# A change to a kernel

A Trainium2 kernel in raw Bass. Each change is traced through the code before it is run; then its result is given, and at the end why.

## The inputs

From the reference program:

~~~python
D_MODEL = 1024
BATCH = 1
SEQ = 1024
DEPTH = 1
DEC_BATCH = 8
DEC_SEQ = 4
PAST_LEN = 2048
PAGE_SIZE = 128
HEAD_DIM = 64
N_HEADS = 8
N_KV_HEADS = 2
GROUP = N_HEADS // N_KV_HEADS
ATTN_WIDTH = N_HEADS * HEAD_DIM
KV_WIDTH = N_KV_HEADS * HEAD_DIM
CMP_BLOCK = 64
CMP_HIDDEN = 128
SEL_BLOCK = CMP_BLOCK
N_SEL = 16
WINDOW = 512
WIN_QBLOCK = 128
SEL_QBLOCK = 64
ROT_DIM = HEAD_DIM // 4
ROPE_THETA = 500000.0
RNN_WIDTH = D_MODEL - ATTN_WIDTH
RNN_BLOCKS = 8
RNN_BLOCK_W = RNN_WIDTH // RNN_BLOCKS
CONV_W = 4
LRU_C = 8.0
D_FF = ((8 * D_MODEL + 3 * 256 - 1) // (3 * 256)) * 256
IN_COLS = 2 * RNN_WIDTH + ATTN_WIDTH + 6 * KV_WIDTH + 3 * N_HEADS
ATTN_SCALE = HEAD_DIM ** -0.5
EPS = 1e-6
NEG_INF = -1e30
FORCE_SCORE = 1e4
kernel_name = 'hymba_rglru_nsa_adaln_step'
~~~

The reference program's inputs, by name, type and shape:

~~~text
x_prompt: float32 [1, 1024, 1024]
x_sample: float32 [8, 4, 1024]
cache_cmp_kv: float32 [1, 160, 128, 2, 2, 64]
cache_sel_kv: float32 [1, 160, 128, 2, 2, 64]
state_win_kv: float32 [1, 8, 512, 2, 2, 64]
state_conv: float32 [1, 8, 3, 512]
state_lru_h: float32 [1, 8, 512]
page_table: int32 [8, 16]
c_prompt: float32 [1, 1024]
c_sample: float32 [8, 1024]
ln1_g: float32 [1, 1024]
ln2_g: float32 [1, 1024]
w_ada: float32 [1, 1024, 6144]
b_ada: float32 [1, 6144]
w_in: float32 [1, 1024, 2328]
conv_w: float32 [1, 4, 512]
conv_b: float32 [1, 512]
lru_wa: float32 [1, 8, 64, 64]
lru_ba: float32 [1, 512]
lru_wx: float32 [1, 8, 64, 64]
lru_bx: float32 [1, 512]
lru_lambda: float32 [1, 512]
cmp_pe: float32 [1, 2, 64, 64]
cmp_w1: float32 [1, 2, 64, 64, 128]
cmp_w2: float32 [1, 2, 128, 64]
gn_rnn: float32 [1, 512]
gn_attn: float32 [1, 512]
w_out: float32 [1, 1024, 1024]
w_gate: float32 [1, 1024, 2816]
w_up: float32 [1, 1024, 2816]
w_down: float32 [1, 2816, 1024]
final_g: float32 [1024]
~~~

## The kernel

This version passes the check below. Parts that the changes do not touch are left out, as marked.

~~~python
import math
from contextlib import ExitStack
import numpy as np
import concourse.bass as bass
from concourse import mybir
F32 = mybir.dt.float32
F32R = mybir.dt.float32r
I32 = mybir.dt.int32
ALU = mybir.AluOpType
ACT = mybir.ActivationFunctionType
AX = mybir.AxisListType.X
ds = bass.ds
P = 128
D_MODEL = 1024
SEQ = 1024
DEC_BATCH = 8
DEC_SEQ = 4
# ... lines 18 to 20 left out
HEAD_DIM = 64
N_HEADS = 8
N_KV = 2
GROUP = N_HEADS // N_KV
ATTN_WIDTH = N_HEADS * HEAD_DIM
# ... lines 26 to 44 left out
TILES = SEQ // P
NG = 3
GR = ROWS // NG
KR = RNN_WIDTH // P
KA = ATTN_WIDTH // P
KF = D_FF // P
COND = 1 + DEC_BATCH
KV_COLS = 6 * KV_WIDTH
# ... lines 53 to 57 left out
SG = DEC_BATCH // 4
BT = DEC_BATCH // SG
QR = N_KV * DEC_SEQ * GROUP
# ... lines 61 to 64 left out
ROWF = L_CHUNK * 2 * KV_WIDTH
NFREE = N_SEL - 3
NCAND = NBS - 2
# ... lines 68 to 76 left out
class Steps:
    def __init__(self, eng, sem):
        self.eng, self.sem, self.base, self.n = eng, sem, 0, 0
    def done(self, ins):
        ins.then_inc(self.sem, 1)
        self.n += 1
    def fence(self):
        self.eng.wait_ge(self.sem, self.base + self.n)
    def then(self, ins):
        self.done(ins)
        self.fence()
    def enter(self, i, per):
        self.start, self.per = self.base + self.n, per
        self.base, self.n = self.start + i * per, 0
    def leave(self, trips):
        assert self.n == self.per, (self.n, self.per)
        self.base, self.n = self.start + trips * self.per, 0
# ... lines 94 to 170 left out
def load_and_condition(k, xT, x_nat, w, f_nat, mods, vec, state, cT, ident, ones, eps, page_rows, page_parts, ahead):
    nc, ps, d = k.nc, k.ps, k.dram
    (ident_loaded, vec_loaded, cond_loaded, state_loaded, x_loaded0, x_loaded1, x_loaded2, x_loaded3, x_loaded4, w_loaded0, w_loaded1,
     w_loaded2, w_loaded3, cond_ready, small_turned, small_copied, x_turned, x_copied_v, x_copied_a, mods_summed, mods_copied,
     mods_turned, consts_set, sq_clear, x_squared, x_rooted, x_rated, x_scaled, pages_loaded, pages_ready, stepped) = k.sems(
# ... lines 176 to 185 left out
    with ExitStack() as st:
# ... lines 187 to 198 left out
        def _(sp):
# ... lines 200 to 209 left out
        def _(pool):
# ... lines 211 to 213 left out
            for name, (a, b) in VEC.items():
                src = d[name]
                while len(src.shape) > 1:
                    src = src.rearrange("a b -> (a b)") if len(src.shape) == 2 else src.rearrange("a b c -> (a b c)")
                pool.dma_start(vec_nat[a:b, :], src.rearrange("(r n) -> r n", n=P)).then_inc(vec_loaded, 16)
# ... lines 219 to 223 left out
        def _(pe):
# ... lines 225 to 261 left out
        def _(act):
# ... lines 263 to 289 left out
        def _(dve):
# ... lines 291 to 349 left out
def project_and_recur(k, load, n_blocks, first, h_hi, h_f, h_lo, hT, w_hi, w_lo, x_nat, streams, set1, wa, w_ada, f_nat, tables, vec, state, mods,
# ... lines 351 to 354 left out
    (hi_done, lo_done, used, gain_ready, tail_turned, tail_scaled, rows_turned, rows_v, rows_a, x_hi_done, x_lo_done, x_lo_pool, taken0,
     taken1, stepped) = k.sems(" ".join("s2_" + n for n in (
# ... lines 357 to 362 left out
    raw, loaded, taken, ada_loaded = first.raw, first.loaded, [taken0, taken1], [ada_loaded0, ada_loaded1]
# ... lines 364 to 376 left out
    z_in, z_gate, qT = streams[:, 0:KR], streams[:, KR:2 * KR], streams[:, 2 * KR:]
# ... lines 378 to 386 left out
    with ExitStack() as st:
# ... lines 388 to 394 left out
        def _(sp):
# ... lines 396 to 434 left out
        def _(pe):
# ... lines 436 to 483 left out
            for n in range(2, n_blocks):
# ... lines 485 to 487 left out
                if h == 0 and n >= 4:
                    pe.wait_ge(taken[p], n // 4)
# ... lines 490 to 509 left out
        def _(act):
# ... lines 511 to 515 left out
            def sigmoid(c, g):
                act.wait_ge(gated, 6 * c + g + 1)
                a, b = groups[g % NG]
                dst, bias = (i_of, "lru_bx") if g // NG else (r_of, "lru_ba")
                act.activation(dst[c % 2][:, a:b], ps[6][:, 0:GR], ACT.Sigmoid, bias=V[bias][:, c:c + 1]).then_inc(gate_taken, 1)
# ... lines 521 to 532 left out
            for n in range(1, n_blocks):
# ... lines 534 to 540 left out
                if s == 0 and 0 <= b < KR:
                    act.wait_ge(taken[b % 2], b // 2 + 3)
# ... lines 543 to 561 left out
        def _(pool):
# ... lines 563 to 571 left out
        def _(dve):
# ... lines 573 to 576 left out
            def take(n):
# ... lines 578 to 581 left out
                r.then_inc(taken[p], 1)
# ... lines 583 to 612 left out
            def history(c):
                dve.wait_ge(taken[c % 2], c // 2 + 1)
# ... lines 615 to 668 left out
            dve.tensor_tensor(tail, tail, bcast(shifts(slice(0, KD))[:, :, 1:COND], 3, DEC_SEQ), ALU.add).then_inc(tail_scaled, 1)
# ... lines 670 to 714 left out
            dve.wait_ge(taken[0], n_blocks // 4)
            dve.wait_ge(taken[1], n_blocks // 4 - 1)
def keys_and_values(k, tabs_loaded, last_stored, rot, rot_loaded, w, w_loaded, w1, w1_loaded, qtmp, z_sq, z_rstd, hT, qT, qR, z_gate, gn_rnn, kvn, kT, gates, k_new, v_new, gate_rows, ident, ones, eps,
# ... lines 718 to 723 left out
    HN = NAT_COLS // 2
    T9 = TILES + 1
    with ExitStack() as st:
# ... lines 727 to 740 left out
        def _(sp):
# ... lines 742 to 757 left out
            for b in range(DEC_BATCH):
                sp.dma_start(d["new_win_sample"][0, b].rearrange("s c h d -> s (c h d)")[WINDOW - DEC_SEQ:WINDOW, :],
                             kvn[b * DEC_SEQ:(b + 1) * DEC_SEQ, TILES, 2 * W2:3 * W2]).then_inc(kv_stored, 16)
        @block.tensor
        def _(pe):
# ... lines 763 to 773 left out
            for t in range(T9):
# ... lines 775 to 787 left out
                if t in Z_AFTER:
                    g = Z_AFTER[t]
                    pe.wait_ge(turned_taken, KA * NG)
# ... lines 791 to 807 left out
        def _(pool):
# ... lines 809 to 828 left out
        def _(act):
            for t in range(T9):
# ... lines 831 to 837 left out
                dst, src = gates[0:n, t, :], bank[0:n, KV_COLS - HN:HN]
                if t == TILES:
                    dst = dst.rearrange("p (k g x) -> p k g x", k=N_KV, x=3)
                    src = src.rearrange("p (x k g) -> p k g x", k=N_KV, x=3)
                act.activation(dst, src, ACT.Sigmoid).then_inc(gates_ready, 1)
# ... lines 843 to 852 left out
            for h in range(N_KV):
                act.dma_start(scratch[h], gates[0:RS, TILES, h * 3 * GROUP:(h + 1) * 3 * GROUP]).then_inc(scratch_stored, 16)
        @block.vector
        def _(dve):
# ... lines 857 to 926 left out
def compress(k, w1, w1_loaded, ck_s, cv_s, ck_p, cv_p, ident, page_rows, space, cmp_stored):
# ... lines 928 to 944 left out
    with ExitStack() as st:
        rows = [[space[:, (2 * g + p) * ROWF:(2 * g + p + 1) * ROWF] for p in range(2)] for g in range(SG)]
# ... lines 947 to 966 left out
        def _(sp):
            for j in range(N_KV):
# ... lines 969 to 971 left out
                sp.dma_start(w2k[:, j, j * HEAD_DIM:(j + 1) * HEAD_DIM], d["cmp_w2"][0, 0]).then_inc(w2_loaded, 16)
# ... lines 973 to 987 left out
        def _(pool):
# ... lines 989 to 1000 left out
        def _(pe):
# ... lines 1002 to 1005 left out
            with pe.Fori(0, TRIPS) as i:
                for p in range(2):
                    def turn(v):
                        at = p * STEPS + v
                        src, n = source(v, p)
# ... lines 1011 to 1048 left out
            for h in range(N_KV):
                m = pe.matmul(ps[7][0:NBP, h * HEAD_DIM:(h + 1) * HEAD_DIM], lhsT=hid_p[:, 1, h * NPB:h * NPB + NBP], rhs=w2v[:, :],
                              start=True, stop=True)
            m.then_inc(out_summed, 1)
            for b in range(DEC_BATCH):
                g, r = b // BT, (b % BT) * NBS
                for h in range(N_KV):
                    m = pe.matmul(ps[g][0:NBS, (b % BT) * KV_WIDTH + h * HEAD_DIM:(b % BT) * KV_WIDTH + (h + 1) * HEAD_DIM],
                                  lhsT=hid[:, 1, g, h * P + r:h * P + r + NBS], rhs=w2v[:, :], start=True, stop=True)
                if b % BT == BT - 1:
                    m.then_inc(out_summed, 1)
        def copy_turn(eng, copy, copied, e, i, p, v):
            at = p * STEPS + v
            n = counts[turn_of(v)[0]]
            eng.wait_ge(turned, i * (2 * STEPS) + at + 1)
            eng.wait_ge(multiplied, i * (2 * STEPS) + at - 1 + AHEAD)
            for h in range(N_KV):
                copy(zt[at % 2][e * HEAD_DIM:(e + 1) * HEAD_DIM, :, h * n:(h + 1) * n],
                     ps[4 + 2 * (at % 2) + e][h * HEAD_DIM:(h + 1) * HEAD_DIM, 0:2 * n].rearrange("p (c n) -> p c n", c=2)
                     ).then_inc(copied, 1)
        @block.scalar
        def _(act):
# ... lines 1071 to 1075 left out
            for c in range(2):
                for g in range(SG + 1):
                    dst = hid[:, c, g, :] if g < SG else hid_p[:, c, :]
                    act.activation(dst, sums(g, c), ACT.Gelu_apprx_tanh, bias=bias[:, c:c + 1]
                                   ).then_inc(hid_ready, 1)
        @block.vector
        def _(dve):
# ... lines 1083 to 1090 left out
            dve.wait_ge(out_summed, 1)
# ... lines 1092 to 1094 left out
            for g in range(SG):
                dve.wait_ge(out_summed, g + 2)
                dve.tensor_copy(cv_s[:, g * BT:(g + 1) * BT, :], ps[g][0:NBS, :].rearrange("p (b n) -> p b n", b=BT)
                                ).then_inc(out_taken, 1)
            dve.wait_ge(out_taken, 5)
def window_views(win_space, score_space):
    at = PAST_LEN + RS + WINDOW + RS + 2 * 4 * P
    return (win_space[:, 0:BT * WP * 2 * KV_WIDTH].rearrange("p (b t n) -> p b t n", b=BT, t=WP), score_space[:, at:at + WP * P])
def load_window(sp, d, g, wkv, win_loaded):
    for b in range(BT):
        sp.dma_start(wkv[:, b, :, :], d["state_win_kv"][0, g * BT + b].rearrange("(p t) c h d -> p t (c h d)", p=P)
                     ).then_inc(win_loaded, 16)
def prompt_attention(k, q_plain, q_rot, qT, qR, kvn, kT, gates, ck_p, cv_p, attnT, attn_sum, ident, ones, kv_stored, scratch_stored,
# ... lines 1108 to 1117 stand in the diff
    N = len(order)
    PER = N // KA
    tiles_of = [list(range(t + 1)) if br == 1 else list(range(max(0, t - WT), t + 1)) for _, t, br, _ in order]
    place = [u % 2 * 1024 + (0 if len(x) <= 4 else 512 - len(x) * P // 2) for u, x in enumerate(tiles_of)]
    second = [len(x) > 4 for x in tiles_of]
    upto = [sum(second[:u + 1]) for u in range(N)]
    HQ = SEQ // 2
    DONE = N + 4
    CMP_AT, SHIFT_AT, EXP_AT, PROBS_AT, TURN_AT, COPY_AT = 3, 4, 4, 6, 9, 10
    FIRST_HALF_AT = PER // 2 + 3
    SECOND_HALF_AT = 3
    with ExitStack() as st:
        diag_b, tail_b, ident_b = [sb(nc, st, n, [P, P], mybir.dt.bfloat16) for n in ("diag_b", "tail_b", "ident_b")]
        at = 0
# ... lines 1132 to 1137 left out
        probs = [take_space(SEQ), take_space(SEQ)]
        acc = take_space(SEQ)
        diag, tail = probs[0][:, 0:P], probs[0][:, P:2 * P]
        flat_kT = kT[:, :, :].rearrange("p a n -> p (a n)")
        pT = [flat_kT[:, p * SEQ:(p + 1) * SEQ].rearrange("p (j n) -> p j n", j=TILES) for p in range(2)] + [
            kvn[:, 0:TILES, p * P:(p + 1) * P] for p in range(2)]
        own = [slice(h * HEAD_DIM, (h + 1) * HEAD_DIM) for h in range(N_KV)]
        KS = [sb(nc, st, f"k_halves{h}", [P, 2, SEQ], F32R) for h in range(N_KV)]
        QD = [sb(nc, st, f"q_doubled{h}", [P, SEQ], F32R) for h in range(N_KV)]
        QL = [sb(nc, st, f"q_lo{h}", [P, SEQ], F32R) for h in range(N_KV)]
        ck_pair = sb(nc, st, "ck_pair", [P, N_KV, NBP])
        nmax = sb(nc, st, "neg_max", [P, 4])
        den = sb(nc, st, "den", [P, 4])
        coef = sb(nc, st, "coef", [P, 4])
        gsel = [sb(nc, st, f"gate_pair{p}", [P, TILES, 3, N_KV]) for p in range(2)]
        cs = sb(nc, st, "cmp_probs", [P, TILES, N_KV, NBP])
        cst = sb(nc, st, "cmp_stat", [P, 2, TILES, N_KV])
# ... lines 1155 to 1160 stand in the diff
        def _(sp):
            sp.dma_start(diag[:, :], d["mask_diag"]).then_inc(masks_loaded, 16)
            sp.dma_start(tail[:, :], d["mask_tail"]).then_inc(masks_loaded, 16)
            sp.dma_start(space[:, 0:TILES * NBP], d["mask_cmp"]).then_inc(masks_loaded, 16)
            sp.wait_ge(v_clear, 1)
            for x in range(4):
                for h in range(N_KV):
                    r = x * N_KV * NBP + h * NBP
                    sp.dma_start(vx[r:r + NBP, x, h * HEAD_DIM:(h + 1) * HEAD_DIM], cv_p[:, h * HEAD_DIM:(h + 1) * HEAD_DIM]
                                 ).then_inc(v_spread, 16)
            sp.wait_ge(scratch_stored, 16 * N_KV)
            for g in range(SG):
                for b in range(BT):
                    for h in range(N_KV):
                        r0, row = b * QR + h * DEC_SEQ * GROUP, (g * BT + b) * DEC_SEQ
                        sp.dma_start(gate_rows[r0:r0 + DEC_SEQ * GROUP, g, :],
                                     d["gate_scratch"][h, row:row + DEC_SEQ, :].rearrange("s (g x) -> (s g) x", x=3)
                                     ).then_inc(gates_loaded, 16)
            sp.wait_ge(q_lo_done, 2 * N_KV * KA)
            sp.wait_ge(cmp_scored, KA)
            sp.wait_ge(queries_spread, 2 + 2 * DEC_BATCH * N_KV)
            wkv, mask_win = window_views(win_space, score_space)
            load_window(sp, d, 0, wkv, win_loaded)
            sp.dma_start(mask_win, d["mask_win"]).then_inc(mask_win_loaded, 16)
            sp.wait_ge(kv_stored, 16 * (4 + DEC_BATCH))
# ... lines 1186 to 1222 stand in the diff
                if i:
                    pe.wait_ge(cmp_copied, i)
                if i >= 2:
                    pe.wait_ge(copied1, upto[(i - 1) * PER - 1])
                for t in range(TILES):
                    m = pe.matmul(ps[5][:, t * N_KV * NBP:(t + 1) * N_KV * NBP], lhsT=qT[:, i, t * P:(t + 1) * P],
                                  rhs=ck_pair[:, :, :].rearrange("p h n -> p (h n)"), start=True, stop=True)
                m.then_inc(cmp_scored, 1)
            def compress_turn(i):
                pe.wait_ge(cmp_probs, i + 1)
                flat = cs[:, :, :, :].rearrange("p t h n -> p (t h n)")
                for j in range(2):
                    m = pe.transpose(ps[5][:, j * P:(j + 1) * P], flat[:, j * P:(j + 1) * P], ident[:, :])
                m.then_inc(cmp_turned, 1)
            def qk(n):
                i, t, br, h = order[n]
                if n % PER in (0, PER // 2):
                    need = 2 * N_KV * i + N_KV * (1 + (n % PER) // (PER // 2))
                    pe.wait_ge(q_doubled, need)
                    pe.wait_ge(q_lo_done, need)
                if n >= 2:
                    pe.wait_ge(probs_ready, n - 1)
                k0, w, at = tiles_of[n][0] * P, len(tiles_of[n]) * P, place[n]
                tile = slice(t * P, (t + 1) * P)
                masks = {w - P: diag_b}
                if br == 2 and t >= WT:
                    masks[0] = tail_b
                for a, b in ([(0, max(w, 2 * P))] if w <= 512 else [(0, w // 2), (w // 2, w)]):
                    held = [(x, m) for x, m in masks.items() if a <= x < b]
                    keys = slice(k0 + a, k0 + b)
                    pe.matmul(psum[:, at + a:at + b], lhsT=QD[h][:, tile], rhs=KS[h][:, br - 1, keys],
                              start=True, stop=False, skip_group_check=True)
                    m = pe.matmul(psum[:, at + a:at + b], lhsT=QL[h][:, tile], rhs=KS[h][:, br - 1, keys],
                                  start=False, stop=not held, skip_group_check=True)
                    for x, mask in held:
                        m = pe.matmul(psum[:, at + x:at + x + P], lhsT=ident_b[:, :], rhs=mask[:, :],
# ... lines 1259 to 1265 stand in the diff
                for j in range(min(w, 4)):
                    m = pe.transpose(ps[4][:, j * P:(j + 1) * P], probs[n % 2][:, j * P:(j + 1) * P], ident[:, :])
                m.then_inc(turned0, 1)
                if second[n]:
                    if upto[n] >= 2:
                        pe.wait_ge(copied1, upto[n] - 1)
                    pe.wait_ge(cmp_copied, min(trip_of(n)[0] + 2, KA))
                    for j in range(4, w):
                        m = pe.transpose(ps[5][:, (j - 4) * P:(j - 3) * P], probs[n % 2][:, j * P:(j + 1) * P], ident[:, :])
                    m.then_inc(turned1, 1)
            def weighted(v):
                i, t, br, _ = order[2 * v]
                bank = ps[6 + t % 2]
                if br == 1:
                    if v >= 4:
                        pe.wait_ge(taken, (v // 2 - 1) * N_KV)
                    pe.wait_ge(cmp_copied, i + 1)
                    pe.matmul(bank[:, 0:P], lhsT=vx[:, t % 4, :], rhs=cT[i % 2][:, t // 4, :], start=True, stop=False, skip_group_check=True)
                pe.wait_ge(copied0, 2 * v + 2)
                if second[2 * v + 1]:
                    pe.wait_ge(copied1, upto[2 * v + 1])
                tiles = tiles_of[2 * v]
                for j, kt in enumerate(tiles):
                    for h in range(N_KV):
                        col = 2 * KV_WIDTH * br + KV_WIDTH + h * HEAD_DIM
                        m = pe.matmul(bank[own[h], 0:P], lhsT=kvn[:, kt, col:col + HEAD_DIM], rhs=pT[(2 * v + h) % 4][:, j, :],
                                      start=False, stop=(br == 2 and j == len(tiles) - 1), skip_group_check=True)
                m.then_inc(out_summed, 1)
# ... lines 1294 to 1300 left out
            for n in range(2, DONE):
                i, u = trip_of(n)
                if n < N:
                    qk(n)
                if 0 <= n - 2 < N:
                    turn(n - 2)
                if i + 1 < KA:
# ... lines 1308 to 1313 left out
            for t in range(TILES):
                pe.wait_ge(squared, t + 1)
                m = pe.matmul(ps[4][:, 2 * t:2 * t + 2], lhsT=acc[:, t * P:(t + 1) * P], rhs=ones[:, 0:2], start=True, stop=True)
            m.then_inc(rows_summed, 1)
        @block.scalar
        def _(act):
            def double(i, half):
                cols = slice(half * HQ, (half + 1) * HQ)
                for h in range(N_KV):
                    act.wait_ge(q_hi_done, (i * 2 + half) * N_KV + h + 1)
                    act.activation(QD[h][own[1 - h], cols], QD[h][own[h], cols].bitcast(F32), ACT.Copy).then_inc(q_doubled, 1)
            def exp(n):
                act.wait_ge(max_ready, n + 1)
                if n >= 2:
                    act.wait_ge(turned0, n - 1)
                    if second[n - 2]:
# ... lines 1330 to 1336 stand in the diff
                act.wait_ge(turned0, n + 1)
                if n >= 4:
                    act.wait_ge(out_summed, (n - 4) // 2 + 1)
                w = min(len(tiles_of[n]), 4)
                act.activation(pT[n % 4][:, 0:w, :], ps[4][:, 0:w * P].rearrange("p (j n) -> p j n", j=w), ACT.Copy).then_inc(copied0, 1)
            def take(v):
                i, t, _, _ = order[2 * v]
                act.wait_ge(out_summed, v + 1)
                for h in range(N_KV):
                    head = i + h * GROUP
                    act.activation(attnT[own[head % 2], head // 2, t * P:(t + 1) * P], ps[6 + t % 2][own[h], 0:P], ACT.Copy
                                   ).then_inc(taken, 1)
            def compress_exp(i):
                act.wait_ge(cmp_shifted, i + 1)
                act.activation(cs[:, :, :, :], cs[:, :, :, :], ACT.Exp).then_inc(cmp_exp, 1)
# ... lines 1352 to 1356 left out
            for n in range(DONE + 1):
                i, u = trip_of(n)
                if 0 <= n - 2 < N:
                    copy(n - 2)
                if n < N:
                    exp(n)
                if n < N and u == EXP_AT and i + 1 < KA:
                    compress_exp(i + 1)
                if n < N and u == FIRST_HALF_AT and i + 1 < KA:
                    double(i + 1, 0)
                if n < N and u == SECOND_HALF_AT and i:
                    double(i, 1)
                if n % 2 == 1 and n >= 5 and order[n - 5][2] == 2:
                    take((n - 5) // 2)
        @block.vector
        def _(dve):
            s = Steps(dve, stepped)
            def stage(i, half):
                cols = slice(half * HQ, (half + 1) * HQ)
                at = (i * 2 + half) * N_KV
                if i:
                    dve.wait_ge(scored, (i - 1) * PER + (half + 1) * PER // 2)
                for h in range(N_KV):
                    dve.tensor_scalar(QD[h][own[h], cols], qR[own[h], i, cols], SCALE, None, ALU.mult).then_inc(q_hi_done, 1)
                for h in range(N_KV):
                    dve.wait_ge(q_hi_done, at + h + 1)
                    dve.scalar_tensor_tensor(QL[h][own[h], cols], qR[own[h], i, cols], SCALE, QD[h][own[h], cols].bitcast(F32),
                                             ALU.mult, ALU.subtract).then_inc(q_lo_done, 1)
            def pick_gates(i):
                for h in range(N_KV):
                    s.done(dve.tensor_copy(gsel[i % 2][:, :, :, h], gates[:, 0:TILES, :].rearrange("p t (b h) -> p t b h", b=3)[
                        :, :, :, i + h * GROUP]))
                s.fence()
            def compress_shift(i):
                dve.wait_ge(cmp_scored, i + 1)
# ... lines 1392 to 1395 left out
                dve.tensor_tensor(cs[:, :, :, :], cs[:, :, :, :], bcast(cst[:, 0, :, :], 3, NBP), ALU.subtract
                                  ).then_inc(cmp_shifted, 1)
            def compress_weigh(i):
                dve.wait_ge(cmp_exp, i + 1)
# ... lines 1400 to 1402 left out
                s.then(dve.tensor_tensor(cst[:, 1, :, :], cst[:, 1, :, :], gsel[i % 2][:, :, 0, :], ALU.mult))
                dve.tensor_tensor(cs[:, :, :, :], cs[:, :, :, :], bcast(cst[:, 1, :, :], 3, NBP), ALU.mult
                                  ).then_inc(cmp_probs, 1)
            def compress_copy(i):
                dve.wait_ge(cmp_turned, i + 1)
                if i >= 2:
                    dve.wait_ge(out_summed, (i - 1) * PER // 2)
                dve.tensor_copy(cT[i % 2][:, :, :], ps[5][:, 0:2 * P].rearrange("p (a n) -> p a n", a=2)).then_inc(cmp_copied, 1)
            def top(n):
                dve.wait_ge(scored, n + 1)
                if n >= 4:
                    dve.wait_ge(probs_ready, n - 3)
                w = len(tiles_of[n]) * P
                dve.tensor_reduce(nmax[:, n % 4:n % 4 + 1], psum[:, place[n]:place[n] + w], AX, ALU.max,
                                  negate=True).then_inc(max_ready, 1)
            def copy(n):
                if second[n]:
                    dve.wait_ge(turned1, upto[n])
                    if n >= 4:
                        dve.wait_ge(out_summed, (n - 4) // 2 + 1)
                    w = len(tiles_of[n])
                    dve.tensor_copy(pT[n % 4][:, 4:w, :], ps[5][:, 0:(w - 4) * P].rearrange("p (j n) -> p j n", j=w - 4)
                                    ).then_inc(copied1, 1)
            def weigh(n):
                i, t, br, h = order[n]
# ... lines 1428 to 1436 stand in the diff
                s.done(dve.tensor_scalar(ck_pair[own[h], h, :], ck_p[own[h], :], SCALE, None, ALU.mult))
            s.fence()
            dve.wait_ge(masks_loaded, 48)
            for dst, src in ((diag_b, diag), (tail_b, tail), (ident_b, ident)):
                dve.tensor_copy(dst[:, :], src[:, :]).then_inc(masks_cast, 1)
            stage(0, 0)
            for h in range(N_KV):
                dve.wait_ge(k_hi_done, h + 1)
                split_lo(dve, KS[h][own[1 - h], :, :], kT[own[h], :, 0:SEQ], KS[h][own[h], :, :]).then_inc(k_lo_done, 1)
            compress_shift(0)
            pick_gates(0)
            compress_weigh(0)
# ... lines 1449 to 1452 left out
            for n in range(1, DONE):
                i, u = trip_of(n)
                if n - 1 < N:
                    weigh(n - 1)
                if n < N:
                    top(n)
                if 0 <= n - 2 < N:
                    copy(n - 2)
                if i + 1 < KA:
# ... lines 1462 to 1470 left out
                if 0 < i < KA and u == SECOND_HALF_AT:
# ... lines 1472 to 1475 left out
def return_rows(sp, d, g, out, attn, out_stored, out_back):
    sp.dma_start(d["attn_scratch"][g].rearrange("b r n -> (b r) n"), out).then_inc(out_stored, 16)
    sp.wait_ge(out_stored, 16 * (g + 1))
    for b in range(BT):
        for h in range(N_KV):
            src = d["attn_scratch"][g, b, h * DEC_SEQ * GROUP:(h + 1) * DEC_SEQ * GROUP,
                                    h * HEAD_DIM:(h + 1) * HEAD_DIM].rearrange("(s q) n -> s q n", q=GROUP)
            row = (g * BT + b) * DEC_SEQ
            sp.dma_start(attn[row:row + DEC_SEQ, TILES, h * GROUP * HEAD_DIM:(h + 1) * GROUP * HEAD_DIM].rearrange(
                "s (q n) -> s q n", q=GROUP), src).then_inc(out_back, 16)
def sample_attention(k, q_plain, q_rot, k_new, v_new, gate_rows, ck_s, cv_s, page_parts, attn, ident, eps, space, win_space,
                     score_space, gates_loaded, out_stored, out_back, first_loaded, win_loaded, mask_win_loaded, attn_sum, rate_rows):
    nc, ps, d = k.nc, k.ps, k.dram
    (masks_loaded, earlier_loaded, consts_set, misc_summed, misc_taken, k_turned, k_copied_v, k_copied_a, k_used,
     chunk_taken, exp_ready, exp_done, cmp_norm, probs_scaled, p_turned, p_copied_v, p_copied_a, p_used, kv_used, opened, out_done,
     out_taken, attn_rooted, stepped, act_stepped, *kv_loaded) = k.sems(" ".join("s7_" + n for n in (
         "masks_loaded earlier_loaded consts_set misc_summed misc_taken k_turned k_copied_v k_copied_a k_used "
         "chunk_taken exp_ready exp_done cmp_norm probs_scaled p_turned p_copied_v p_copied_a p_used kv_used opened out_done "
         "out_taken attn_rooted stepped act_stepped kv_loaded0 kv_loaded1 kv_loaded2 kv_loaded3").split()))
    NS, NW = PAST_LEN + RS, WINDOW + RS
    CH = 5
    UN = CH * BT
    TURNS = [("cmp", 0, 0, False), ("win", 0, 4, False), ("win", 4, 1, True)] + [
# ... lines 1499 to 1505 left out
    with ExitStack() as st:
        kv = sb(nc, st, "past_kv", [P, BT, TP, 2 * KV_WIDTH])
# ... lines 1508 to 1519 left out
        square = NCAND * NCAND
        earlier = space[:, 0:square].rearrange("p (a b) -> p a b", a=NCAND)
        ranks = space[:, square:3 * square].rearrange("p (x a b) -> p x a b", x=2, a=NCAND)
        same = space[:, 3 * square:3 * square + P]
# ... lines 1524 to 1535 left out
        def copied(eng, count_v, count_a, n, base):
            eng.wait_ge(count_a if n % 2 else count_v, base + n // 2 + 1)
        @block.sync
        def _(sp):
            sp.dma_start(mask_new[:, :, :].rearrange("p g n -> p (g n)"), d["mask_new"]).then_inc(masks_loaded, 16)
            sp.dma_start(same, d["same_query"]).then_inc(masks_loaded, 16)
            sp.dma_start(space[:, 0:square], d["earlier"]).then_inc(earlier_loaded, 16)
# ... lines 1543 to 1554 left out
        def _(pool):
            pool.memset(zero[:, :], 0.0).then_inc(consts_set, 1)
            for g in range(SG):
                for b in range(BT):
                    n = g * BT + b
                    if g:
                        pool.wait_ge(kv_used, n - BT + 1)
# ... lines 1562 to 1566 left out
        def _(pe):
            pe.wait_ge(consts_set, 1)
            pe.wait_ge(mask_win_loaded, 16)
            for g in range(SG):
# ... lines 1571 to 1581 left out
                def turn_k(w):
# ... lines 1583 to 1586 left out
                    if w == 0:
                        pe.wait_ge(win_loaded, 16 * BT * (g + 1))
                    if c == 1:
                        pe.wait_ge(kv_loaded[b], 16 * (g + 1))
                    src = wkv if c == 0 else kv
# ... lines 1592 to 1595 left out
                def score(w):
# ... lines 1597 to 1606 left out
                    rows = slice(b * QR, (b + 1) * QR)
                    pe.matmul(ps[BANK[c]][rows, :], lhsT=q_rot[:, g * BT + b, rows], rhs=kTs[n % 4], start=True, stop=True,
                              skip_group_check=True).then_inc(k_used, 1)
                def turn_p(j):
                    br, tile, count, new = TURNS[j]
# ... lines 1612 to 1623 left out
                def pv(j):
                    br, tile, count, new = TURNS[j]
# ... lines 1626 to 1639 left out
                def pv_past():
                    for i in range(TP):
                        for b in range(BT):
                            rows = slice(b * QR, (b + 1) * QR)
# ... lines 1644 to 1686 left out
        def copy_k(eng, copy, count, g, w):
            n = g * UN + w
            eng.wait_ge(k_turned, n + 1)
            if n >= 4:
                eng.wait_ge(k_used, n - 3)
            copy(kTs[n % 4], ps[2 + n % 2]).then_inc(count, 1)
        def copy_p(eng, copy, count, g, j):
            n = g * NT + j
            br, tile, c, new = TURNS[j]
            eng.wait_ge(p_turned, n + 1)
            if j in SLOTTED and g * NU + SLOTTED.index(j) >= 2:
                eng.wait_ge(p_used, g * NU + SLOTTED.index(j) - 1)
# ... lines 1699 to 1705 left out
        def _(act):
# ... lines 1707 to 1727 left out
        def _(dve):
# ... lines 1729 to 1732 left out
            for g in range(SG):
# ... lines 1734 to 1740 left out
                def weight(j, gate, rows, dst):
                    s.then(dve.reciprocal(stat[:, j, 2:3], stat[:, j, 1:2]))
                    if j == 0:
                        dve.tensor_scalar(cmp_[:, :], cmp_[:, :], stat[:, j, 2:3], None, ALU.mult).then_inc(cmp_norm, 1)
                        dve.wait_ge(cmp_norm, g + 1)
                        dve.tensor_scalar(dst, rows, gate_rows[:, g, gate:gate + 1], None, ALU.mult).then_inc(probs_scaled, 1)
                    else:
                        s.then(dve.tensor_tensor(stat[:, j, 2:3], stat[:, j, 2:3], gate_rows[:, g, gate:gate + 1], ALU.mult))
                        dve.tensor_scalar(dst, rows, stat[:, j, 2:3], None, ALU.mult).then_inc(probs_scaled, 1)
                def take_chunk(c):
                    dve.wait_ge(k_used, g * UN + (BT if c == 0 else UN - 2 * (CH - 1) + 2 * c))
# ... lines 1752 to 1793 left out
                if g:
                    dve.wait_ge(kv_used, BT * g)
# ... lines 1796 to 1839 left out
def trunk(k, attnT, rate_rows, s_base, h_base, first_base, first_raw, loaded0, sample_out, out_stored, out_back, streams_flat, h_flat, attn, z_gate, xT, mods, vec, ident, ones, eps,
# ... lines 1841 to 1845 left out
    (attn_squared, attn_rooted, gain_loaded, attn_scaled, rates_spread, rows_scaled, z_hi_done, z_lo_done, attn_turned, m_hi_done, m_lo_done, x_mid, x_out,
     mid_acc, n3_summed, n3_rooted, n3_rated, h_scaled, h_ready, h_hi_done, h_lo_done, pad_clear, out_acc,
     last_squared, last_acc, x_gained, n4_summed, n4_rooted, n4_rated, y_turned, y_taken_a, y_taken_v, y_stored0, y_stored1, tail_stored,
     stepped, act_stepped, pool_stepped) = k.sems(" ".join("s10_" + n for n in (
# ... lines 1850 to 1866 left out
    with ExitStack() as st:
# ... lines 1868 to 1874 left out
        sq = sb(nc, st, "ff_sq", [P, GR])
# ... lines 1876 to 1888 left out
        at = 2 * KR * ROWS + KD * GR
# ... lines 1890 to 1904 left out
        def _(sp):
# ... lines 1906 to 1929 left out
            for j in range(YT):
                n, parts = rows_out(d, NG - 1, j)
                for h, taken in ((0, y_taken_a), (1, y_taken_v)):
                    sp.wait_ge(taken, (NG - 1) * YT + j + 1)
                    for a, b, dst in parts:
                        sp.dma_start(dst[:, h * 512:(h + 1) * 512], y[j][a:b, h * 512:(h + 1) * 512]).then_inc(tail_stored, 16)
# ... lines 1936 to 1940 left out
        def _(pe):
# ... lines 1942 to 2064 left out
        def _(act):
# ... lines 2066 to 2071 left out
            def part(p):
# ... lines 2073 to 2079 left out
                dst, src = part_views(p, m_hi)
                split_hi(act, dst, src).then_inc(m_hi_done, 1)
# ... lines 2082 to 2099 left out
            def take_out(g, j, bank, steps):
                n = min(P, GR - j * P)
                act.wait_ge(y_turned, steps)
# ... lines 2103 to 2191 left out
        def _(dve):
# ... lines 2193 to 2197 left out
            def part(p):
                dve.wait_ge(m_hi_done, p + 1)
                dst, src = part_views(p, m_lo)
                split_lo(dve, dst, src, part_views(p, m_hi)[0]).then_inc(m_lo_done, 1)
            def scale(g):
                dve.wait_ge(rates_spread, 1)
                a, b = g * GR, min(SEQ, (g + 1) * GR)
                for x, y in ((a, min(b, 512)), (max(a, 512), b)):
                    if x < y:
                        for c in range(KA):
                            rows = attnT[:, c, x:y]
# ... lines 2209 to 2246 left out
            def take_out(g, j, bank, steps):
                n = min(P, GR - j * P)
                dve.wait_ge(y_turned, steps)
# ... lines 2250 to 2358 left out
        def _(pool):
            s = Steps(pool, pool_stepped)
            def sum_squares(x_of, acc, ready, n0, done):
                for c in range(KD):
# ... lines 2363 to 2366 left out
                    else:
                        s.then(pool.tensor_tensor(sq[:, :], x, x, ALU.mult))
                        r = pool.tensor_tensor(acc, acc, sq[:, :], ALU.add)
                        if c == KD - 1:
                            s.fence()
                            r.then_inc(done, 1)
                        else:
                            s.then(r)
            def scale_rows(g):
# ... lines 2376 to 2378 left out
                for c in range(KD):
# ... lines 2380 to 2383 left out
                    if x2 < GR:
                        s.done(r)
                        rows = h[:, x2:GR].rearrange("p (b s) -> p b s", b=DEC_BATCH)
# ... lines 2387 to 2403 left out
            pool.dma_start(d["new_win_sample"][0].rearrange("b s c h d -> b s (c h d)")[:, 0:WINDOW - DEC_SEQ, :],
                           d["state_win_kv"][0].rearrange("b s c h d -> b s (c h d)")[:, DEC_SEQ:, :]).then_inc(win_copied, 16)
            for g in range(NG):
                if g + 1 < NG:
                    scale_rows(g + 1)
                if g:
                    for j in range(YT):
# ... lines 2411 to 2414 left out
                        for a, b, dst in parts:
                            pool.dma_start(dst, y[buf][a:b, :]).then_inc(y_stored[buf], 16)
                    pool.wait_ge(n4_summed, g)
                acc = acc_out[:, 0:GR]
# ... lines 2419 to 2435 left out
def hymba_step(nc, dram):
    with ExitStack() as outer:
# ... lines 2438 to 2450 left out
        dram["attn_scratch"] = nc.dram_tensor("attn_scratch", (SG, BT, QR, KV_WIDTH), F32, kind="Internal").ap()
# ... lines 2452 to 2460 left out
        z_in, z_gate, qT = streams[:, 0:KR], streams[:, KR:2 * KR], streams[:, 2 * KR:]
        qR, merged = z_in, streams[:, KR:]
        samp = ExitStack()
        q_plain = sb(nc, samp, "q_plain", [P, DEC_BATCH, P])
        q_rot = sb(nc, samp, "q_rot", [P, DEC_BATCH, P])
# ... lines 2466 to 2476 left out
        attnT = attn[:, 0:TILES, :].rearrange("p t n -> p (t n)").rearrange("p (c r) -> p c r", c=KA)
# ... lines 2478 to 2579 left out
~~~

## The check

Each version is built for the chip and then run in the instruction-level simulator with its race detector on. The run must end, and the outputs must be finite and agree with the reference within bounds. A version can fail by a data race, a semaphore race, a deadlock, NaN or inf, wrong values, a read of memory that it has not written, or a refusal by the build. The simulator fills memory that was never written with NaN and refuses most reads of bytes that still belong to an earlier tile. The race detector takes semaphore waits and drains, with what follows from them, as order. Queue order serves between TensorE's matmuls and transposes, except in the row-tile case below; on another engine it does not order a compute instruction's write after an earlier compute instruction's read, whatever the distance. It also counts as data races, when nothing orders them, two engines on one PSUM bank and 32-partition quadrant, reads included; two matmuls from different row tiles of one tiling mode into one bank and quadrant; and two Pool instructions in which different Q7 cores both read or both write the same 16 partitions, the cores being counted from each operand's start partition. A wait on an engine's compute instruction covers its earlier compute instructions. Most reads of SBUF or PSUM bytes last written under another tensor's name are refused, padding included.

## Change 1, to the kernel above

~~~diff
--- before.py
+++ after.py
@@ -1108,10 +1108,10 @@
                      gate_rows, gates_loaded, space, win_space, score_space, win_loaded, mask_win_loaded):
     nc, ps, psum, d = k.nc, k.ps, k.psum, k.dram
     (masks_loaded, masks_cast, k_hi_done, k_lo_done, q_hi_done, q_doubled, q_lo_done, gates_picked, v_clear, v_spread, scored, max_ready,
-     probs_ready, scaled, turned0, turned1, copied0, copied1, out_summed, taken, stepped, cmp_scored, cmp_shifted, cmp_exp, cmp_probs,
+     probs_ready, scaled_v, scaled_p, coef_ready, turned0, turned1, copied0, copied1, out_summed, taken, stepped, cmp_scored, cmp_shifted, cmp_exp, cmp_probs,
      cmp_turned, cmp_copied, queries_spread, squared, rows_summed, sums_taken, pool_stepped) = k.sems(" ".join("s6_" + n for n in (
          "masks_loaded masks_cast k_hi_done k_lo_done q_hi_done q_doubled q_lo_done gates_picked v_clear v_spread scored max_ready "
-         "probs_ready scaled turned0 turned1 copied0 copied1 out_summed taken stepped cmp_scored cmp_shifted cmp_exp cmp_probs "
+         "probs_ready scaled_v scaled_p coef_ready turned0 turned1 copied0 copied1 out_summed taken stepped cmp_scored cmp_shifted cmp_exp cmp_probs "
          "cmp_turned cmp_copied queries_spread squared rows_summed sums_taken pool_stepped").split()))
     WT = WINDOW // P
     order = [(i, t, br, h) for i in range(KA) for t in range(TILES) for br in (1, 2) for h in range(N_KV)]
@@ -1155,6 +1155,9 @@
         cT = [sb(nc, st, f"cmp_turned{p}", [P, 2, P]) for p in range(2)]
         sq = sb(nc, st, "row_squares", [P, P])
         block = st.enter_context(nc.Block())
+        def wait_scaled(eng, n):
+            _, _, br, h = order[n]
+            eng.wait_ge(scaled_v if br == 1 else scaled_p, n // 4 * 2 + h + 1)
         def trip_of(n):
             return n // PER, n % PER
         @block.sync
@@ -1186,37 +1189,52 @@
         @block.gpsimd
         def _(pool):
             pool.memset(vx, 0.0).then_inc(v_clear, 1)
-            s = Steps(pool, queries_spread)
-            s.done(pool.memset(q_plain[:, :, :], 0.0))
-            s.then(pool.memset(q_rot[:, :, :], 0.0))
-            for b in range(BT):
-                for h in range(N_KV):
-                    part = slice(h * HEAD_DIM, (h + 1) * HEAD_DIM)
-                    c0 = b * QR + h * DEC_SEQ * GROUP
-                    for dst, src in ((q_plain, qT), (q_rot, qR)):
-                        for g in range(SG):
-                            row = SEQ + (g * BT + b) * DEC_SEQ
-                            s.done(pool.tensor_copy(
-                                dst[part, g * BT + b, c0:c0 + DEC_SEQ * GROUP].rearrange("p (s g) -> p s g", g=GROUP),
-                                src[part, :, row:row + DEC_SEQ].rearrange("p g s -> p s g")))
-            s.fence()
+            def spread():
+                s = Steps(pool, queries_spread)
+                s.done(pool.memset(q_plain[:, :, :], 0.0))
+                s.then(pool.memset(q_rot[:, :, :], 0.0))
+                for b in range(BT):
+                    for h in range(N_KV):
+                        part = slice(h * HEAD_DIM, (h + 1) * HEAD_DIM)
+                        c0 = b * QR + h * DEC_SEQ * GROUP
+                        for dst, src in ((q_plain, qT), (q_rot, qR)):
+                            for g in range(SG):
+                                row = SEQ + (g * BT + b) * DEC_SEQ
+                                s.done(pool.tensor_copy(
+                                    dst[part, g * BT + b, c0:c0 + DEC_SEQ * GROUP].rearrange("p (s g) -> p s g", g=GROUP),
+                                    src[part, :, row:row + DEC_SEQ].rearrange("p g s -> p s g")))
+                                yield
+                s.fence()
             s = Steps(pool, pool_stepped)
-            for i in (1, KA - 1):
-                for t in range(TILES):
-                    pool.wait_ge(taken, (i * TILES + t + 1) * N_KV)
-                    rows = slice(t * P, (t + 1) * P)
-                    for n, c in enumerate((i // 2, 2 + i // 2)):
-                        x = attnT[:, c, rows]
-                        if i == 1 and n == 0:
-                            s.then(pool.tensor_tensor(acc[:, rows], x, x, ALU.mult))
-                            continue
-                        s.then(pool.tensor_tensor(sq[:, :], x, x, ALU.mult))
-                        r = pool.tensor_tensor(acc[:, rows], acc[:, rows], sq[:, :], ALU.add)
-                        if i == KA - 1 and n:
-                            r.then_inc(squared, 1)
-                            pool.wait_ge(squared, t + 1)
-                        else:
-                            s.then(r)
+            def square(tile):
+                i, t = tile // TILES, tile % TILES
+                pool.wait_ge(taken, (tile + 1) * N_KV)
+                rows = slice(t * P, (t + 1) * P)
+                for n, c in enumerate((i // 2, 2 + i // 2)):
+                    x = attnT[:, c, rows]
+                    if i == 1 and n == 0:
+                        s.then(pool.tensor_tensor(acc[:, rows], x, x, ALU.mult))
+                        continue
+                    s.then(pool.tensor_tensor(sq[:, :], x, x, ALU.mult))
+                    r = pool.tensor_tensor(acc[:, rows], acc[:, rows], sq[:, :], ALU.add)
+                    if i == KA - 1 and n:
+                        r.then_inc(squared, 1)
+                        pool.wait_ge(squared, t + 1)
+                    else:
+                        s.then(r)
+            steps = spread()
+            for n in range(N + 12):
+                if n < N and order[n][2] == 2:
+                    w, j = len(tiles_of[n]) * P, slice(n % 4, n % 4 + 1)
+                    pool.wait_ge(coef_ready, n // 4 * 2 + order[n][3] + 1)
+                    pool.tensor_scalar(probs[n % 2][:, 0:w], probs[n % 2][:, 0:w], coef[:, j], None, ALU.mult).then_inc(scaled_p, 1)
+                if n >= 10 and n % 4 == 2 and (n - 10) // 4 // TILES in (1, KA - 1):
+                    square((n - 10) // 4)
+                if n < PER:
+                    next(steps, None)
+            for _ in steps:
+                pass
+            pool.wait_ge(scaled_p, N // 2)
         @block.tensor
         def _(pe):
             def compress_scores(i):
@@ -1259,7 +1277,7 @@
                                       start=False, stop=(x, mask) == held[-1], skip_group_check=True)
                 m.then_inc(scored, 1)
             def turn(n):
-                pe.wait_ge(scaled, n + 1)
+                wait_scaled(pe, n)
                 w = len(tiles_of[n])
                 if n >= 1:
                     pe.wait_ge(copied0, n)
@@ -1330,7 +1348,7 @@
                         act.wait_ge(turned1, upto[n - 2])
                 w = len(tiles_of[n]) * P
                 if n >= 4:
-                    act.wait_ge(scaled, n - 3)
+                    wait_scaled(act, n - 4)
                 act.activation(probs[n % 2][:, 0:w], psum[:, place[n]:place[n] + w], ACT.Exp,
                                bias=nmax[:, n % 4:n % 4 + 1], accum_out=den[:, n % 4:n % 4 + 1]).then_inc(probs_ready, 1)
             def copy(n):
@@ -1428,9 +1446,16 @@
                 j = slice(n % 4, n % 4 + 1)
                 w = len(tiles_of[n]) * P
                 dve.wait_ge(probs_ready, n + 1)
+                if br == 2 and n >= 4:
+                    wait_scaled(dve, n - 4)
                 s.then(dve.reciprocal(coef[:, j], den[:, j]))
-                s.then(dve.tensor_tensor(coef[:, j], coef[:, j], gsel[i % 2][:, t, br, h:h + 1], ALU.mult))
-                dve.tensor_scalar(probs[n % 2][:, 0:w], probs[n % 2][:, 0:w], coef[:, j], None, ALU.mult).then_inc(scaled, 1)
+                r = dve.tensor_tensor(coef[:, j], coef[:, j], gsel[i % 2][:, t, br, h:h + 1], ALU.mult)
+                if br == 2:
+                    r.then_inc(coef_ready, 1)
+                else:
+                    s.then(r)
+                if br == 1:
+                    dve.tensor_scalar(probs[n % 2][:, 0:w], probs[n % 2][:, 0:w], coef[:, j], None, ALU.mult).then_inc(scaled_v, 1)
             s.then(dve.memset(ck_pair[:, :, :], 0.0))
             for h in range(N_KV):
                 s.done(dve.memset(QL[h][own[1 - h], :].bitcast(F32), 0.0))
~~~

### Trace

1. The hunks in order.
- Semaphore list: `scaled` gives way to `scaled_v`, `scaled_p`, `coef_ready`, two more in all.
- New `wait_scaled(eng, n)`: waits on `scaled_v` (br 1) or `scaled_p` (br 2) at `n // 4 * 2 + h + 1`.
- Pool: the query spread becomes a generator, the squares become `square(tile)`, and a loop to `N + 12` adds an in-place `tensor_scalar` on `probs[n % 2]` with pointer scalar `coef[:, j]`.
- PE `turn`: `wait_scaled(pe, n)`.
- ACT `exp`: `wait_scaled(act, n - 4)`.
- DVE `weigh`: for br 2 a new wait, the increment of `coef_ready`, and no scaling.

2. Numbers. KA = 4, TILES = 8, N = 4·8·2·2 = 128, PER = 32. In `order`, n % 4 = 0, 1 are br 1 (h = 0, 1) and n % 4 = 2, 3 are br 2. SG = 2, BT = 4, WT = 4.

3. Counts. `scaled_v` is raised by DVE alone, at n = 0, 1, 4, 5: values 1, 2, 3, 4; the formula gives 1, 2, 3, 4. `scaled_p` is raised by Pool alone, at n = 2, 3, 6, 7: values 1 to 4, the formula the same; n = 127 gives 31·2 + 2 = 64 = N // 2, the closing wait. `coef_ready` is raised by DVE alone at br 2, and the Pool wait uses the same expression. Each semaphore has one producer queue, so each value names one instruction.

4. Can Pool read `coef` or `probs` early? Pool scale(n) waits `coef_ready`, raised on `dve.tensor_tensor(coef[:, j], ...)`, which follows `dve.wait_ge(probs_ready, n + 1)`. Both the coefficient and exp(n) are complete. The bytes of `probs` are written by exp(n) under the same view. Both operands are SBUF and start at partition 0; the Trainium skill page "GPSIMD Engine Reference" bars only PSUM operands and has core k on partitions 16k to 16k+15. The dtype of `space` and the builder's treatment of a Pool pointer scalar are not printed.

5. Can `probs[n % 2]` be overwritten early? exp(n + 2) waits `turned0 >= n + 1` (and `turned1` when `second[n]`); turn(n) stands behind `wait_scaled(pe, n)`. For n = 2: exp(4) needs `turned0 >= 3`, turn(2), which needs `scaled_p >= 1`. DVE's scale(4) on `probs[0]` follows exp(4), so it is also behind Pool's scale(2).

6. Slots of `coef` and `den`. Slots 2 and 3 belong to br 2. weigh(6) rewrites slot 2 after `wait_scaled(dve, 2)`, `scaled_p >= 1`, so Pool has finished reading. exp(6) rewrites `den` slot 2 after `wait_scaled(act, 2)`, which follows `coef_ready >= 1` and the fenced reciprocal of weigh(2). Slots 0 and 1 keep the old all-DVE chain: weigh(4) waits exp(4), which waits `scaled_v >= 1`. The unfenced br 2 multiply is followed on DVE by `top`, `copy` and weigh(n + 1), none of which touches slot j. DVE writes slot 3 while Pool reads slot 2: other bytes.

7. The multiply that reads `gsel[i % 2]` lost its fence for br 2. Can `pick_gates(i + 2)` overwrite it unordered? The last reader of trip 0 is weigh(31). weigh(32) is br 1 and runs `s.then(dve.reciprocal(...))`, a wait on a later DVE instruction that covers earlier ones. The call of `pick_gates` in the loop is left out; it is unchanged and stands under `i + 1 < KA`, for an overwrite in trip i ≥ 1. At n = 32 only weigh(31) has been issued, from n = 33 on weigh(32) has. The constants run from 3 to 10 and `pick_gates(0)` sits between `compress_shift(0)` and `compress_weigh(0)`, which indicates u ≥ 4. `Steps` counts stay consistent, since br 2 calls `done` once and br 1 twice, with the fence computed from the running count.

8. Pool neighbours. Scale(n) and scale(n + 1) use different `probs` buffers. scale(6) after scale(2) on `probs[0]` is chained through step 5. All start at partition 0. The spread copies sit at n < 32; the generator yields 4·2·2·2 = 32 times, one per n. For h = 1 they start at partition 64, so by the check's counting core 0 handles partitions 64 to 79; they touch `q_plain`, `q_rot`, `qT`, `qR` only, bytes that no scale or square touches. The first `next` at n = 0 emits both memsets and the fence at 2. The trailing `for _ in steps` runs the fence at 34, equal to SP's `2 + 2 * DEC_BATCH * N_KV` = 34.

9. The spread now ends later. Who overwrites its sources? SP loads `wkv` only after `queries_spread >= 34`. `attnT`, `pT`, `QD` are other tensors; DVE and PE only read `qR` and `qT`. PE's `compress_scores` reads `qT` columns below SEQ, Pool reads from SEQ upward, both in SBUF.

10. Squares. Tile index = (n − 10) // 4 at n % 4 = 2: tiles 8 to 15 at n = 42 to 70, tiles 24 to 31 at n = 106 to 134, inside `range(140)`. At n = 138 tile 32 gives 4, excluded. At n = 10, tile 0 gives trip 0, excluded. The wait `(tile + 1) * N_KV` equals the old one, the order and fences are the same. `acc`, `sq` and `attnT` are not touched by the scales.

11. Does Pool's new order close a cycle? square(T) comes after scale(4T + 10) and before scale(4T + 11), and needs the take of tile T, v = 2T + 1. ACT issues it at loop n = 4T + 7, after exp(4T + 7) and copy(4T + 5). exp(4T + 7) needs turn(4T + 5) and scale(4T + 3); copy(4T + 5) needs turn(4T + 5). `out_summed >= 2T + 2` needs weighted(2T + 1), whose place in PE's loop is left out. The passing order bounds it: ACT's exp(4T + 8) comes after the take, turn(4T + 8) needs that exp, so weighted(2T + 1) is issued before turn(4T + 8), well ahead of turn(4T + 11). Everything the take needs rests on scales up to 4T + 7, already issued. For T = 31 no scale remains after n = 127, and `squared` reaches 8.

12. The spread copies carry no waits after the first fence, so they block nothing. Does scale(n) depend on SP? `v_spread` DMAs come before SP's wait on `queries_spread`; what follows that wait feeds only the later stage. `wait_scaled(dve, n - 4)` needs scale(n − 4), which needs weigh(n − 4) and at most a square of tile T with 4T + 11 ≤ n − 4, settled in step 11.

13. Values and resources. The multiply is the same product on another engine. Two added semaphores count against the 256 on the core, of which some are reserved (Trainium skill page "Trainium Architecture — The Big Picture"); the total cannot be formed from the printed lines. No SBUF is added.

14. Weighing. No certain fault is found. The riskiest new access is Pool's read of `coef[:, j]` against DVE's rewrite four steps later, closed by `wait_scaled(dve, n - 4)`; next is the cycle through `square`, closed by its lag of ten steps. Remaining risks are the semaphore total, the builder's acceptance of the Pool `tensor_scalar`, and the unprinted place of `pick_gates`. The version is expected to pass.

Verdict before the run: it passes the check (chance of passing: 77 in 100).

### Result

The version failed with a data race.

~~~text
RaceCondition: Serialization hazard (Pool instruction with Q7 core 4 reading SBUF partitions 64-79 then Pool instruction with Q7 core 0 reading SBUF partitions 64-79): the earlier instruction is Pool instruction #99 and engine Pool is only synchronized with Pool instructions through #94 when the current instruction issues; two Q7 cores both reading, or both writing, the same 16 SBUF partitions at the same time can corrupt data and hang the Pool engine (seen on trn2 hardware). Make the Pool engine wait for the earlier instruction's completion before it issues the current one.
Earlier instruction:
I-3916 :  PL TensorScalarPtr wait:S[s6_coef_ready]>=2 out=[dt.float32@hT_set+6272:[[8448, 128], [1, 128]]] in=[dt.float32@hT_set+6272:[[8448, 128], [1, 128]], dt.float32@coef_set+3:[[4, 128], [1, 1]]] op0=AluOpType.mult reverse0=False op1=AluOpType.bypass reverse1=False apply_transpose=False is_tensor_scalar_addr=False is_scalar_tensor_tensor=False is_tensor_tensor_scan=False negate_second_output=False  update:S[s6_scaled_p]++1
Current instruction:
I-3918 :  PL TensorCopy out=[dt.float32@q_plain_set+65552:[[1024, 64], [1, 16]]] in=[dt.float32@streams_set+820480:[[12672, 64], [1, 4], [1056, 4]]]  update:S[s6_queries_spread]++1
~~~

## Trying a fix

The earlier instruction, Pool #99, waits `s6_coef_ready` at 2: it is scale(3), 128 partitions from partition 0, so core 4 reads 64-79. The current one is the spread's first h = 1 copy, emitted at n = 4 with `part` starting at 64, so core 0 reads 64-79. Pool's last own wait covers only #94. `next(steps, None)` in the scale loop set this off. Step 8 saw both core numberings but dismissed them because the bytes differ; the hazard concerns partitions. The reverse slip is printed too: scale(6) follows h = 1 copies issued by `s.done` without a fence, as does scale(34) after the last copy. A repair that keeps the interleaving must have Pool held in both directions, by a wait or an explicit drain; fencing each copy and each scale does this.

~~~diff
--- before.py
+++ after.py
@@ -1201,5 +1201,5 @@
                             for g in range(SG):
                                 row = SEQ + (g * BT + b) * DEC_SEQ
-                                s.done(pool.tensor_copy(
+                                s.then(pool.tensor_copy(
                                     dst[part, g * BT + b, c0:c0 + DEC_SEQ * GROUP].rearrange("p (s g) -> p s g", g=GROUP),
                                     src[part, :, row:row + DEC_SEQ].rearrange("p g s -> p s g")))
@@ -1229,4 +1229,5 @@
                     pool.wait_ge(coef_ready, n // 4 * 2 + order[n][3] + 1)
                     pool.tensor_scalar(probs[n % 2][:, 0:w], probs[n % 2][:, 0:w], coef[:, j], None, ALU.mult).then_inc(scaled_p, 1)
+                    wait_scaled(pool, n)
                 if n >= 10 and n % 4 == 2 and (n - 10) // 4 // TILES in (1, KA - 1):
                     square((n - 10) // 4)
~~~

After scale(n), `wait_scaled(pool, n)` waits for that scale's own count before any copy; `s.then` completes each copy before the next scale. The squares and scales all start at partition 0. The counts stay 34 and 64, and no semaphore is added. Each new wait is for an instruction already issued on Pool's in-order queue, so no new cycle arises. A second fault hidden until now, likely around the unprinted `pick_gates` call or the later stages, is the remaining risk. Chance of passing: 85 in 100.

The patched version passed the check.

The run confirms that the two waits order the spread copies and the scales in both directions under the check; the patched version was not run on a chip. The patch cures the fault and keeps the interleaving. It adds more order than needed: the wait after each scale persists past the last copy, and the h = 0 copies, which share the scales' core numbering, are fenced too. Neither wait was run alone. Waits in both directions are needed only while copies and scales alternate: with every copy issued before the first scale, the closing `s.fence()` of `spread` would separate them.

## Why change 1 failed

The deciding rule is the check's: two unordered Pool instructions race when different Q7 cores both read or both write the same 16 partitions, whatever the bytes. In the passing kernel the copies ran alone, between `s.then(pool.memset(q_rot[:, :, :], 0.0))` and `s.fence()`. The message reports corruption and hangs on trn2, and the Trainium skill page "GPSIMD Engine Reference" agrees that consecutive Pool instructions are no barrier.

The trace in hindsight. Step 8 held the deciding fact and closed on the wrong test: "bytes that no scale or square touches". It assumed that disjoint bytes suffice, but the check's Pool rule compares partitions and cores.

Writing out Pool's queue for n = 0 to 4 would have shown that after the memsets' fence at 2 Pool waits only on `coef_ready`, and that these waits for scale(2) and scale(3) cover no copy and no scale. The same step saw that the fence at 34 now runs after the loop and did not ask what it used to separate.

Step 14's "No certain fault is found" is therefore false, and so is its ranking of the `coef[:, j]` read as the riskiest new access. The counts in steps 3, 10 and 11 recount correctly. The trace named no second fault; the lines behind its residual risks stand unchanged in the patched version, which passed the check, so none of those risks made a fault there.

To carry over. When a change reorders Pool instructions whose operands start at different partitions, or drops a wait between them, list the Pool queue in issue order. For each pair in which different Q7 cores, counted from each operand's start partition, both read or both write the same 16 partitions, find a wait or an explicit drain that holds the later instruction until the earlier one has completed. In an interleaved queue such pairs occur in both orders. Different tensors do not close the question.
